# A change to a kernel

A Trainium2 kernel in Tile for eight cores. Each change is traced through the code before it is run; then its result is given, and at the end why.

## The inputs

From the reference program:

~~~python
D_MODEL = 1024
BATCH = 1
SEQ = 256
DEPTH = 4
N_MIXERS = 3
PLE_DIM = 256
D_FF = 4 * D_MODEL
EPS = 1e-6
NEG_INF = -1e30
S5_GROUP = 16
S5_GROUPS = D_MODEL // S5_GROUP
S5_STATE = 64
S5_CHUNK = 128
FOX_HEADS = 16
FOX_HEAD_DIM = D_MODEL // FOX_HEADS
FOX_IN = 3 * D_MODEL + FOX_HEADS
Q_BLOCK = 128
GLA_HEADS = 4
GLA_KD = D_MODEL // 2
GLA_VD = D_MODEL
GLA_DK = GLA_KD // GLA_HEADS
GLA_DV = GLA_VD // GLA_HEADS
GLA_RANK = 16
GLA_GATE_NORM = 16.0
GLA_CHUNK = 64
GLA_IN = 2 * GLA_KD + 2 * GLA_VD + GLA_RANK
N_A = (DEPTH + 2) // 3
N_B = (DEPTH + 1) // 3
N_C = DEPTH // 3
kernel_name = "hybrid_s5_fox_gla_trunk"
~~~

The reference program's inputs, by name, type and shape, before any split over the cores:

~~~text
x: bfloat16 [1, 256, 1024]
p: bfloat16 [4, 1, 256, 256]
norm_mix: bfloat16 [4, 1024]
norm_mlp: bfloat16 [4, 1024]
norm_ple: bfloat16 [4, 1024]
s5_w_in: bfloat16 [2, 1024, 1024]
s5_lam_re: bfloat16 [2, 64, 64]
s5_lam_im: bfloat16 [2, 64, 64]
s5_log_dt: bfloat16 [2, 64]
s5_b_re: bfloat16 [2, 64, 64, 16]
s5_b_im: bfloat16 [2, 64, 64, 16]
s5_c_re: bfloat16 [2, 64, 16, 64]
s5_c_im: bfloat16 [2, 64, 16, 64]
s5_d: bfloat16 [2, 1024]
s5_w_glu: bfloat16 [2, 1024, 2048]
s5_w_out: bfloat16 [2, 1024, 1024]
fox_w_in: bfloat16 [1, 1024, 3088]
fox_b_f: bfloat16 [1, 16]
fox_w_out: bfloat16 [1, 1024, 1024]
gla_w_in: bfloat16 [1, 1024, 3088]
gla_w_g2: bfloat16 [1, 16, 512]
gla_b_g: bfloat16 [1, 512]
gla_norm: bfloat16 [1, 1024]
gla_w_out: bfloat16 [1, 1024, 1024]
mlp_w1: bfloat16 [4, 1024, 4096]
mlp_w2: bfloat16 [4, 4096, 1024]
ple_proj: bfloat16 [4, 256, 1024]
ple_gate: bfloat16 [4, 1024, 1024]
final_norm: bfloat16 [1024]
~~~

## The kernel

This version passes the check below. Parts that the changes do not touch are left out, as marked.

~~~python
import heapq
import math
import concourse.bass as bass
from concourse import mybir
BF = mybir.dt.bfloat16
F32 = mybir.dt.float32
HF = mybir.dt.float16
ACT = mybir.ActivationFunctionType
ALU = mybir.AluOpType
AX = mybir.AxisListType
ALL = ("core_a", "core_b", "hbm")
D = 1024
EPS = 1e-6
L = 4
NCH = 128 // L
MAGIC = 12582912.0
# ... lines 17 to 21 left out
PI_IN = 3.1415925
# ... lines 23 to 60 left out
WINDOW, WARM = 3.4, 3000
LAT = 0.16
TABLES = {ACT.Exp: (0,), ACT.Tanh: (0, 11), ACT.Gelu_apprx_tanh: (11,), ACT.Softplus: (24,), ACT.Sin: (30,)}
class Fut:
    def __init__(self):
        self.set, self.v = False, None
class Task:
    def __init__(self, gen, t, bias):
# ... lines 69 to 75 stand in the diff
        self.n = math.prod(sh[1:])
        self.f32 = name == "matmul" and ins[-1].dtype == F32
        self.held = name == "matmul" and not kw.get("stop", True)
        self.sbuf16 = all(str(x.dtype) != str(F32) for x in list(outs) + list(ins))
        self.scaled = not isinstance(kw.get("scale", 1.0), (int, float)) or kw.get("bias") is not None
# ... lines 81 to 101 left out
        self.K, self.eng, self.k = K, eng, key
# ... lines 103 to 111 left out
class Kernel:
    def __init__(self, tc, ins, outs, cp, wp, rp, sp, pp):
        self.tc, self.nc, self.ins, self.out = tc, tc.nc, ins, outs[0]
        self.cp, self.wp, self.rp, self.sp, self.pp_ = cp, wp, rp, sp, pp
        self.hres = [None, None]
        self.W, self.pieces, self.chain = {}, [], []
        self.now, self.link = 0.0, 0.0
        self.side, self.uses, self.slots = False, {}, {}
        self.gens, self.futs = [], {}
        self.slot, self.rot, self.wr, self.rd = {}, {}, {}, {}
        self.free = dict.fromkeys(("pe", "dve", "act", "pool"), 0.0)
        self.actset, self.last_pe = None, None
        self.cols, self.warming = [], False
        nc = tc.nc
        E = self.e = type("Engines", (), {})()
        E.tensor, E.vector = Engine(self, nc.tensor, "pe"), Engine(self, nc.vector, "dve")
        E.scalar, E.gpsimd, E.sync = Engine(self, nc.scalar, "act"), Engine(self, nc.gpsimd, "pool"), nc.sync
    def spawn(self, gen, dt=0.0, bias=0.0):
        self.gens.append(Task(gen, self.now + dt, bias))
        return self.gens[-1]
    def loop(self):
        while self.gens:
            best = None
            for i, t in enumerate(self.gens):
                r = self.start_of(t)
                if r is None:
                    continue
                sticky = 0 if t is self.last_pe and isinstance(t.op, Op) and t.op.eng == "pe" else 1
# ... lines 140 to 146 stand in the diff
            _, t, s = best
            self.now = max(self.now, s - t.bias) if t.bias else max(self.now, s)
            self.step(t, s)
# ... lines 150 to 172 left out
    def ready(self, op):
# ... lines 174 to 177 left out
        for k in op.wk:
            e, end = self.wr.get(k, (None, 0.0))
            if e != op.eng:
                r = max(r, end + LAT)
            for e, end in self.rd.get(k, {}).items():
                if e != op.eng:
                    r = max(r, end + LAT)
        return r
# ... lines 186 to 192 stand in the diff
        if op.name == "send":
            self.free[op.eng] = s + 0.1
            b = max(s + 0.6, self.link)
            self.link = b + op.wire
            end = b + op.wire + 0.35
        else:
            self.free[op.eng] = end
        for k in op.rk:
            d = self.rd.setdefault(k, {})
            d[op.eng] = max(d.get(op.eng, 0.0), end if op.name != "send" else s + 1.2)
        for k in op.wk:
# ... lines 204 to 214 stand in the diff
    def key(self, ap):
        n = ap.name if isinstance(ap.name, str) else ap.name()
        return self.slot.get(n, n)
    def seen(self, tile, t):
        self.wr[self.key(tile[:])] = ("dma", t)
    def fut(self, *key):
        if key not in self.futs:
            self.futs[key] = Fut()
        return self.futs[key]
    def set(self, f, v=None):
# ... lines 225 to 230 stand in the diff
        self.slot[t[:].name] = f"{tag}#{n % bufs}"
        return t
    def bank(self, h, shape, dt=F32):
        return self.slotted(self.pp_, shape, dt, f"A{h}", 2, f"bank{h}")
    def sbank(self, shape, dt=F32):
        return self.slotted(self.pp_, shape, dt, "S", 1, "sbank")
    def side_lock(self):
        while self.side:
            yield 0.3
        self.side = True
    def wk(self, name, shape, dt=HF, bufs=1, tag=None):
        return self.slotted(self.sp, shape, dt, tag or name, bufs, name)
    def plan_w(self, name, src, kt, cols, step, tag=None, bufs=1):
# ... lines 244 to 246 left out
    def plan(self, name, shape, parts, tag=None, bufs=1):
        cell = {}
        def piece(i, last):
            def go(force):
# ... lines 251 to 257 left out
                ks, sub, src = parts[i]
# ... lines 259 to 274 left out
    def feed(self, n=1000, force=False):
        for _ in range(n):
            if not self.pieces:
                return
            ins = self.pieces[0](force)
            if ins is None:
                return
            self.pieces.pop(0)
            after = self.chain[-NDEPTH] if len(self.chain) >= NDEPTH else self.anchor
            if after is not None:
                self.tc.add_manual_dep(ins.ins, after.ins.name, SYNC, reason="pace the loads")
            self.chain.append(ins)
    anchor, wt = None, 0.0
    def w(self, name):
        while name not in self.W:
# ... lines 290 to 296 left out
    def plan_weights(self):
        ins, nc = self.ins, self.nc
        pid = nc.sync.partition_id()
        own = bass.ds(pid * 128, 128)
        def glu(j, nm):
            src = ins["s5_w_glu"][j].rearrange("(k p) (z c) -> p k z c", p=128, z=2)
            self.plan("glu" + nm, [128, 8, 2, 128],
                      [(slice(k, k + 2), z, src[:, k:k + 2, z, own]) for z in (1, 0) for k in range(0, 8, 2)], tag="glu")
        def mlp(l):
            self.plan_w(f"w1_{l}", ins["mlp_w1"][l], 8, 512, 1, tag="w1", bufs=2)
            self.plan(f"w2_{l}", [128, 4, 1024], [
                (k, slice(n, n + 512), ins["mlp_w2"][l].rearrange("(k p) f -> p k f", p=128)[:, k, n:n + 512])
                for k in range(4) for n in (0, 512)], tag="w2", bufs=2)
            self.plan(f"p{l}", [128, 2, 256], [(None, None, ins["p"][l, 0].rearrange("(h t) f -> t h f", h=2))], tag="p", bufs=2)
            self.plan_w(f"proj{l}", ins["ple_proj"][l], 2, 128, 2, tag="proj", bufs=2)
            self.plan_w(f"gate{l}", ins["ple_gate"][l], 8, 128, 2, tag="gate", bufs=2)
        self.plan_w("s5in0", ins["s5_w_in"][0], 8, 128, 2, tag="s5in")
        glu(0, "0")
        self.plan_w("s5out0", ins["s5_w_out"][0], 8, 128, 2, tag="s5out")
        mlp(0)
        fw = ins["fox_w_in"][0].rearrange("(k p) c -> p k c", p=128)
        self.plan("foxf", [128, 8, 2], [(None, None, fw[:, :, bass.ds(pid * 2 + 3 * D, 2)])])
        fq = ins["fox_w_in"][0][:, 0:3 * D].rearrange("(k p) (s c) -> p k s c", p=128, s=3)
        self.plan("foxqkv", [128, 8, 3, 128], [(slice(k, k + 2), s, fq[:, k:k + 2, s, own]) for s in range(3) for k in range(0, 8, 2)])
        self.plan_w("foxout", ins["fox_w_out"][0], 8, 128, 2)
        mlp(1)
        gw = ins["gla_w_in"][0].rearrange("(k p) c -> p k c", p=128)
        hd = pid // 2
        self.plan("glag", [128, 8, 16], [(None, None, gw[:, :, 3072:3088])])
        self.plan("glag2", [16, 128], [(None, None, ins["gla_w_g2"][0])])
        offs = (hd * 128, hd * 128 + 512, pid * 128 + 2048)
        self.plan("glaqkr", [128, 8, 3, 128], [(slice(k, k + 2), s, gw[:, k:k + 2, bass.ds(o, 128)])
                                               for s, o in enumerate(offs) for k in range(0, 8, 2)])
        offs = (pid * 128 + 1024, hd * 512 - pid * 128 + (1024 + 128))
        self.plan("glav", [128, 8, 2, 128], [(slice(k, k + 2), s, gw[:, k:k + 2, bass.ds(o, 128)])
                                             for s, o in enumerate(offs) for k in range(0, 8, 2)])
        self.plan_w("glaout", ins["gla_w_out"][0], 8, 128, 2)
        mlp(2)
        self.plan_w("s5in3", ins["s5_w_in"][1], 8, 128, 2, tag="s5in")
        glu(1, "3")
        self.plan_w("s5out3", ins["s5_w_out"][1], 8, 128, 2, tag="s5out")
        mlp(3)
    def run(self):
# ... lines 340 to 370 stand in the diff
                sy.dma_start(out=vrB[4:8, :], in_=ins["norm_ple"][:, :])
                sy.dma_start(out=vrB[8:9, :], in_=ins["final_norm"].rearrange("(o f) -> o f", o=1))
# ... lines 373 to 378 stand in the diff
            g.memset(ones_f[:], 1.0)
            idf = self.idf = cp.tile([128, 128], F32, name="idf")
            g.affine_select(idf[:], ones_f[:], pattern=[[1, 128]], compare_op=ALU.is_equal, fill=0.0, base=0, channel_multiplier=-1)
            self.ident = cp.tile([128, 128], BF, name="ident")
            v.tensor_copy(out=self.ident[:], in_=idf[:])
            self.idh = cp.tile([128, 128], HF, name="idh")
# ... lines 385 to 387 left out
            self.fill = cp.tile([128, 512], BF, name="fill")
            v.memset(self.fill[:], 1.0)
            self.mhalf = cp.tile([128, 1], F32, name="mhalf")
            v.memset(self.mhalf[:], -0.5)
            self.io5 = cp.tile([128, 5], F32, name="io5")
            for k in range(5):
# ... lines 394 to 407 stand in the diff
            self.msem = self.ssem = 0
            outs = [t[:] for r in self.ring + self.sring for t in r]
            with self.tc.collective(replica_groups=[list(range(8))], shared_outs=outs, sems=NMAIN + NSMALL) as cc:
                self.cc = cc
                self.S5 = [None, None]
# ... lines 413 to 423 stand in the diff
        for l in range(4):
            for nm in ("mix", "mlp", "ple"):
                print("vt", h, nm, l, round(self.now, 1))
                if h == 0:
                    self.set(self.fut("start", nm, l))
                if nm == "mlp":
                    yield from self.mlp_layer(l, h)
                elif nm == "ple":
                    yield from self.ple_layer(l, h)
                elif l == 1:
                    yield from self.fox_layer(h)
                elif l == 2:
                    yield from self.gla_layer(h)
                else:
                    yield from self.s5_layer(l // 3, l, h)
    def send(self, h, src, small=False, a2a=False):
# ... lines 440 to 448 left out
        def go():
# ... lines 450 to 455 left out
            inc = cc.remote_dma_broadcast_einops(dst[:], src, remote_sem=sem, **pat)
# ... lines 457 to 461 left out
    def send_h(self, h, hg, sq_src, want):
        H = yield from self.send(h, hg[:])
        N = {k: Fut() for k in ("ms", "rc", "rs")}
        self.spawn(self.norm(h, sq_src, want, N))
        self.H[h], self.N[h] = H, N
    H, N = [None, None], [None, None]
    def norm(self, h, new, want, N):
        nc = self.e
        sq = self.wk(f"sq{h}", [128, 128], BF)
        yield nc.scalar.activation(out=sq[:], in_=new[:], func=ACT.Square)
        ps = self.R[h][0:1, 1, :]
        yield self.mm(ps, self.ones[:, 0:1], sq[:], True, True)
        row = self.wk(f"row{h}", [1, 128], F32)
        yield nc.scalar.copy(out=row[:], in_=ps)
        parts = yield from self.send(h, row[:], small=True)
        ps = self.R[h][:, 1, 0:1]
        yield self.mm(ps, parts[:], self.ones_f[:8, 0:1], True, True)
        ms = self.wk(f"ms{h}", [128, 1], F32, bufs=2)
        yield nc.vector.tensor_scalar(out=ms[:], in0=ps, scalar1=SC * SC / D, scalar2=EPS * SC * SC, op0=ALU.mult, op1=ALU.add)
        self.set(N["ms"], ms)
        if "rc" in want or "rs" in want:
# ... lines 483 to 485 left out
            if "rs" in want:
                ps = yield from self.row_of(h, rc)
                self.set(N["rs"], ps)
    def row_of(self, h, rc):
        ps = self.R[h][:, 0, :]
# ... lines 491 to 495 left out
        yield v.scalar_tensor_tensor(out=hg[:], in0=ps, scalar=g, in1=self.hpg[h][:], op0=ALU.mult, op1=ALU.add)
        new = self.wk(f"hres{h}", [128, 128], F32, bufs=2)
        yield v.tensor_tensor(out=new[:], in0=ps, in1=self.hres[h][:], op=ALU.add)
# ... lines 499 to 503 left out
        yield self.e.scalar.activation(out=t[:], in_=(hres or self.hres[h])[:], func=ACT.Copy, scale=g)
        self.hpg[h] = t
    def startup_x(self):
        nc, cp = self.e, self.cp
        v = nc.vector
        ps = self.bank(0, [128, 2, 128], BF)
        for h in range(2):
            yield nc.tensor.transpose(ps[:, h, :], self.xo[:, h, :], self.ident[:])
        vps = self.bank(1, [128, 6], BF)
        yield nc.tensor.transpose(vps[:], self.vrA[:], self.ident[:6, :6])
        self.vA = cp.tile([128, 6], F32, name="vA")
        yield v.tensor_copy(out=self.vA[:], in_=vps[:])
        self.vAs = cp.tile([128, 6], F32, name="vAs")
        yield v.tensor_scalar(out=self.vAs[:], in0=vps[:], scalar1=SC, scalar2=None, op0=ALU.mult)
        self.gmix = lambda l: self.vAs[:, l:l + 1]
        self.s5d = lambda j: self.vA[:, 4 + j:5 + j]
        for h in range(2):
            hr = self.wk(f"hres{h}", [128, 128], F32, bufs=2)
            yield nc.scalar.copy(out=hr[:], in_=ps[:, h, :])
            self.hres[h] = hr
            hg = self.wk(f"hg{h}", [128, 128], bufs=2)
            ins = yield v.tensor_scalar(out=hg[:], in0=ps[:, h, :], scalar1=self.gmix(0), scalar2=None, op0=ALU.mult)
            yield from self.send_h(h, hg, hr, ("rs",))
            self.set(self.fut("x", h))
        self.rest_of_loads(ins)
    def late_consts(self):
        nc, cp = self.e, self.cp
# ... lines 531 to 535 left out
        yield v.tensor_copy(out=self.vB[:], in_=vps[:])
        self.vBs = cp.tile([128, 11], F32, name="vBs")
        yield v.tensor_scalar(out=self.vBs[:], in0=vps[:], scalar1=SC, scalar2=None, op0=ALU.mult)
# ... lines 539 to 542 left out
        yield v.tensor_scalar(out=self.gnh[:], in0=self.vB[:, 9:10], scalar1=0.5, scalar2=None, op0=ALU.mult)
        self.fbf = cp.tile([2, 1], F32, name="fbf")
        yield v.tensor_copy(out=self.fbf[:], in_=self.fb[:])
        self.side = False
# ... lines 547 to 552 left out
        yield g.tensor_copy(out=self.cmask[:], in_=m[:])
# ... lines 554 to 570 left out
    def ple_pre(self, l):
# ... lines 572 to 579 left out
        yield nc.scalar.copy(out=pT[:], in_=tp[:])
        ps = self.sbank([128, 2, 128])
# ... lines 582 to 585 left out
        yield nc.scalar.activation(out=pp[:], in_=ps[:], func=ACT.Copy, scale=0.5)
        self.side = False
        self.used(f"p{l}", f"p{l}", f"proj{l}", f"proj{l}")
        self.set(self.fut("pp", l), pp)
    def s5_params(self):
        nc, cp = self.e, self.cp
# ... lines 592 to 608 stand in the diff
        b5 = lambda t: t[:].unsqueeze(2).to_broadcast([128, 8, 5])
        io = self.io5[:].unsqueeze(1).to_broadcast([128, 8, 5])
# ... lines 611 to 650 stand in the diff
        a1, a2, a3, a4 = (cs(f"ca{i}", [128, 8]) for i in range(4))
        yield v.scalar_tensor_tensor(out=a1[:], in0=er, scalar=1.0, in1=LD[:, 0], op0=ALU.subtract, op1=ALU.mult)
        yield tt(v, a2[:], ei, LD[:, 1], ALU.mult)
        yield tt(v, a3[:], ei, LD[:, 0], ALU.mult)
# ... lines 655 to 666 stand in the diff
            u = self.wk("zu", [128, 2, 4, 16], F32, tag=f"zu{j}")
            w = self.wk("zw", [128, 2, 4, 16], F32, tag=f"zw{j}")
            B = lambda p: self.Braw[:, p, j]
            yield tt(e, u[:, 0], B(0), cb(a1), ALU.mult)
            yield tt(e, u[:, 1], B(1), cb(a1), ALU.mult)
            yield tt(e, w[:, 0], B(1), cb(a3), ALU.mult)
# ... lines 673 to 719 stand in the diff
            xtp = self.sbank([128, 4, 2, 128], HF) if j else self.bank(0, [128, 4, 2, 128], HF)
            for i in range(4):
                for p in range(2):
# ... lines 723 to 745 stand in the diff
        H, N = self.H[h], self.N[h]
        w = self.w(f"s5in{l}")
        ups = self.bank(h, [128, 128])
        for k in range(8):
            ins = yield self.mm(ups[:], w[:, k, :], H[:, k, :], k == 0, k == 7)
# ... lines 751 to 758 stand in the diff
        yield v.tensor_tensor(out=u[:], in0=us[:], in1=rs, op=ALU.mult)
        for r in range(4):
            q = slice(32 * r, 32 * r + 32)
            if r < 2:
# ... lines 763 to 773 stand in the diff
        for t in range(L):
            yield self.mm(yv[:, :, t:L], d["KD"][:, t, :], uv[:, :, 0:L - t], t == 0, False)
        cs = slice(NCH * h, NCH * h + NCH)
# ... lines 777 to 783 stand in the diff
        yield v.tensor_tensor(out=P1[:], in0=P1[:], in1=P2[:], op=ALU.add)
        if h == 1:
            yield self.fut("scan", l)
            prevR, prevS = self.fut("scan", l).v
# ... lines 788 to 794 stand in the diff
        yield v.tensor_tensor(out=D2[:, 0], in0=R[:, 1], in1=tab[:, 2, :, cs], op=ALU.mult)
        yield v.tensor_tensor(out=D2[:, 1], in0=R[:, 0], in1=tab[:, 3, :, cs], op=ALU.mult)
        yield v.tensor_tensor(out=D1[:], in0=R[:], in1=cosb, op=ALU.mult)
        S = self.wk(f"sS{h}", [128, 2, 4, NCH + 1])
# ... lines 799 to 802 left out
        yield v.tensor_tensor(out=S[:, :, :, 1:NCH + 1], in0=D1[:], in1=D2[:], op=ALU.add)
# ... lines 804 to 811 left out
        yield nc.scalar.activation(out=vv[:], in_=yps[:], func=ACT.Gelu_apprx_tanh)
# ... lines 813 to 822 left out
        yield v.tensor_scalar(out=t[:], in0=t[:], scalar1=0.5, scalar2=0.5, op0=ALU.mult, op1=ALU.add)
        zz = self.wk(f"zz{h}", [128, 128])
        yield v.tensor_tensor(out=zz[:], in0=zps[:, 0, :], in1=t[:], op=ALU.mult)
# ... lines 826 to 836 left out
    def mlp_layer(self, l, h):
        nc = self.e
        v = nc.vector
        H, N = self.H[h], self.N[h]
        if h == 0:
            self.spawn(self.ple_pre(l), 0.5, 0.3)
        w1, w2 = self.w(f"w1_{l}"), self.w(f"w2_{l}")
        a = self.wk(f"act{h}", [128, 4, 128])
        downs = [None, None]
        ups = [None, None]
        for m2 in range(2):
            ups[m2] = self.bank(h, [128, 2, 128])
# ... lines 849 to 855 stand in the diff
            yield v.tensor_tensor(out=a[:, 2 * m2:2 * m2 + 2, :], in0=r[:], in1=r[:], op=ALU.mult)
        for n in range(2):
            downs[n] = self.bank(h, [128, 4, 128])
# ... lines 859 to 872 stand in the diff
        ps = self.bank(h, [128, 128])
        for k in range(8):
            ins = yield self.mm(ps[:], R[:, k, :], self.idh[:], k == 0, k == 7)
        yield from self.residual(h, ps[:], self.gple(l), ("rs",))
    def ple_layer(self, l, h):
        nc = self.e
        v, g = nc.vector, nc.gpsimd
        H, N = self.H[h], self.N[h]
# ... lines 881 to 884 left out
        yield v.tensor_tensor(out=hpre[:], in0=self.hres[h][:], in1=pp, op=ALU.add)
        yield from self.pre_gain(h, gn, hpre)
        w = self.w(f"gate{l}")
        ps = self.bank(h, [128, 128])
# ... lines 889 to 892 left out
        yield nc.scalar.copy(out=gs[:], in_=ps[:])
        yield N["rs"]
        yield v.tensor_tensor(out=gs[:], in0=gs[:], in1=N["rs"].v, op=ALU.mult)
        t = self.wk(f"th{h}", [128, 128], F32)
        yield nc.scalar.activation(out=t[:], in_=gs[:], func=ACT.Tanh, scale=0.5)
        yield v.tensor_tensor(out=t[:], in0=t[:], in1=pp, op=ALU.mult)
        hg = self.wk(f"hg{h}", [128, 128], bufs=2)
        yield v.scalar_tensor_tensor(out=hg[:], in0=t[:], scalar=gn, in1=self.hpg[h][:], op0=ALU.mult, op1=ALU.add)
        new = self.wk(f"hres{h}", [128, 128], F32, bufs=2)
        yield v.tensor_tensor(out=new[:], in0=t[:], in1=hpre[:], op=ALU.add)
# ... lines 903 to 909 left out
        yield v.tensor_copy(out=ht[:], in_=tp[:])
        yield from self.send_h(h, ht, new, ("rc",))
        H, N = self.H[h], self.N[h]
# ... lines 913 to 915 left out
        yield v.tensor_scalar(out=o[:, 0:4, :], in0=H[:, 0:4, :], scalar1=rc[:], scalar2=None, op0=ALU.mult)
        yield nc.scalar.activation(out=o[:, 4:8, :], in_=H[:, 4:8, :], func=ACT.Copy, scale=rc[:])
        nc.sync.dma_start(out=self.out[0, h * 128:(h + 1) * 128, 0:512], in_=o[:, 0:4, :].rearrange("p a b -> p (a b)"))
        yield nc.scalar.dma_start(out=self.out[0, h * 128:(h + 1) * 128, 512:1024], in_=o[:, 4:8, :].rearrange("p a b -> p (a b)"))
    def fox_layer(self, h):
        nc, cp = self.e, self.cp
        v = nc.vector
        H, N = self.H[h], self.N[h]
# ... lines 924 to 927 left out
        kT, vt, F = self.fk, self.fv, self.fF
# ... lines 929 to 940 left out
        yield nc.scalar.copy(out=qs[:], in_=qk[:, 0:2, :])
        fs = self.wk(f"ffs{h}", [2, 128], F32)
        yield nc.scalar.copy(out=fs[:], in_=fps[0:2, :])
# ... lines 944 to 946 left out
        yield v.tensor_tensor(out=z[:], in0=fs[:], in1=rs[0:2, :], op=ALU.mult)
        yield v.tensor_scalar(out=z[:], in0=z[:], scalar1=self.fbf[:], scalar2=None, op0=ALU.add)
        e = self.wk(f"fe{h}", [2, 128], F32)
        yield nc.scalar.activation(out=e[:], in_=z[:], func=ACT.Softplus, scale=-1.0)
# ... lines 951 to 954 left out
        yield v.tensor_tensor(out=kT[:, tk], in0=qs[:, 1, :], in1=rs, op=ALU.mult)
        yield nc.scalar.activation(out=vt[:, h, :], in_=qk[:, 2, :], func=ACT.Copy, scale=rc[:])
# ... lines 957 to 966 left out
        yield v.tensor_tensor_scan(out=F[:, tk], data0=self.ones_f[0:2, :], data1=e[:],
                             initial=(0.0 if h == 0 else F[:, 127:128]), op0=ALU.mult, op1=ALU.add)
# ... lines 969 to 977 left out
        P = self.wk(f"fP{h}", [128, 2, 256])
# ... lines 979 to 981 left out
        yield v.reciprocal(out=ri[:], in_=sm[:])
# ... lines 983 to 989 left out
        yield nc.scalar.copy(out=PT[:, 0, 0:h + 1], in_=tp[:, 0, 0:h + 1])
        yield v.tensor_copy(out=PT[:, 1, 0:h + 1], in_=tp[:, 1, 0:h + 1])
# ... lines 992 to 997 left out
        yield v.tensor_copy(out=ob[:], in_=ops[:])
        X = yield from self.send(h, ob[:])
        yield from self.out_proj(h, "foxout", X, 1)
    def gla_layer(self, h):
        nc = self.e
        v, g = nc.vector, nc.gpsimd
        H, N = self.H[h], self.N[h]
# ... lines 1005 to 1009 left out
        yield nc.scalar.copy(out=gs[:], in_=gps[0:16, :])
# ... lines 1011 to 1015 left out
        yield nc.scalar.copy(out=qs[:], in_=qkr[:])
# ... lines 1017 to 1019 left out
        yield v.tensor_tensor(out=gl[:], in0=gs[:], in1=rs[0:16, :], op=ALU.mult)
        rsb = rs.unsqueeze(1).to_broadcast([128, 3, 128])
        yield v.tensor_tensor(out=qs[:], in0=qs[:], in1=rsb, op=ALU.mult)
# ... lines 1023 to 1029 left out
        yield v.tensor_scalar(out=z[:], in0=g2[:], scalar1=self.glab, scalar2=None, op0=ALU.add)
        yield nc.scalar.activation(out=z[:], in_=z[:], func=ACT.Softplus, scale=-1.0)
        bc = self.wk(f"gbc{h}", [128, 128], F32)
        yield v.tensor_tensor_scan(out=bc[:], data0=self.greset[:], data1=z[:], initial=0.0, op0=ALU.mult, op1=ALU.add)
# ... lines 1034 to 1103 left out
~~~

## The check

Each version is built for the chip and then run in the instruction-level simulator with its race detector on. The run must end, and the outputs must be finite and agree with the reference within bounds. A version can fail by a data race, a semaphore race, a deadlock, NaN or inf, wrong values, a read of memory that it has not written, or a refusal by the build. The simulator fills memory that was never written with NaN and refuses most reads of bytes that still belong to an earlier tile. Tile gives a tile its slot at its first write; tiles of one tag take their slots in the order in which the code first writes them, while other ready work may be reordered; a deadlock over slots is found when the kernel is built.

## Change 1, to the kernel above

~~~diff
--- before.py
+++ after.py
@@ -69,7 +69,7 @@
         self.gen, self.t, self.bias, self.op, self.begun = gen, t, bias, 0.0, False
 class Op:
     def __init__(self, K, eng, name, fn, outs, ins, kw):
-        self.eng, self.name, self.fn, self.kw = eng, name, fn, kw
+        self.eng, self.name, self.fn, self.kw, self.cls = eng, name, fn, kw, 1
         self.wk = [K.key(o) for o in outs]
         self.rk = [K.key(i) for i in ins]
         sh = (ins if name in ("tensor_reduce",) else outs)[0].shape
@@ -140,7 +140,7 @@
                 if sticky == 0 and r[0] <= self.free["pe"]:
                     key = (min(r[0], self.now), -1, 0, i)
                 else:
-                    key = (r[0] + t.bias, 0, r[1], i)
+                    key = (r[0] + t.bias, getattr(t.op, "cls", 1), r[1], i)
                 if best is None or key < best[0]:
                     best = (key, t, r[0])
             assert best is not None, "every generator waits"
@@ -186,7 +186,7 @@
     def issue(self, op, s):
         if op.eng == "pe":
             if s - self.free["pe"] > 0.5 and self.warming:
-                self.warm(0.6 * (s - self.free["pe"]))
+                self.warm(0.55 * (s - self.free["pe"]))
             self.cols = [c for c in self.cols if c[0] > s - 2 * WINDOW]
             self.cols.append((s, op.n))
         end = s + op.cost(self)
@@ -204,11 +204,10 @@
             self.wr[k] = (op.eng if op.name != "send" else "link", end)
         return op.fn()
     def pe_rate(self):
-        return 0.00045 if sum(c for t, c in self.cols if t > self.now - WINDOW) >= WARM else 0.00085
+        return 0.00052 if sum(c for t, c in self.cols if t > self.now - WINDOW) >= WARM else 0.00085
     def warm(self, gap):
-        n = 0
-        while gap > 0.3 + 0.25 * n and n < 8:
-            n += 1
+        c = sum(c for t, c in self.cols if t > self.now - WINDOW)
+        n = max(0, min(int(gap / (512 * self.pe_rate())), math.ceil((1.3 * WARM - c) / 512)))
         for _ in range(n):
             self.nc.tensor.matmul(self.spare[:], self.fill[:, 0:128], self.fill[:], start=True, stop=True, skip_group_check=True)
         self.cols.append((self.now, 512 * n))
@@ -225,6 +224,10 @@
         f.set, f.v = True, v
     def mm(self, out, lhsT, rhs, start, stop):
         return self.e.tensor.matmul(out, lhsT, rhs, start=start, stop=stop, skip_group_check=True)
+    def mm_low(self, *a):
+        op = self.mm(*a)
+        op.cls = 2
+        return op
     def slotted(self, pool, shape, dt, tag, bufs, name):
         t = pool.tile(shape, dt, tag=tag, bufs=bufs, name=name)
         n = self.rot[tag] = self.rot.get(tag, -1) + 1
@@ -340,31 +343,35 @@
         nc, cp, ins = self.nc, self.cp, self.ins
         sy, ac, g, v = nc.sync, nc.scalar, nc.gpsimd, nc.vector
         with self.tc.manual_schedule():
-            self.praw = cp.tile([128, 3, 2, 4], BF, name="praw")
-            sy.dma_start(out=self.praw[:, 0], in_=ins["s5_lam_re"].rearrange("j (r a) n -> (a n) j r", a=2))
-            dt = ins["s5_log_dt"].rearrange("j (r a) -> a j r", a=2)
-            for a in range(2):
-                ac.dma_start(out=self.praw[64 * a:64 * a + 64, 2], in_=dt[a:a + 1].to_broadcast([64, 2, 4]))
-            sy.dma_start(out=self.praw[:, 1], in_=ins["s5_lam_im"].rearrange("j (r a) n -> (a n) j r", a=2))
+            self.plam = cp.tile([128, 2, 2, 4], BF, name="plam")
+            self.pdt = cp.tile([128, 2, 4], BF, name="pdt")
             self.xo = cp.tile([128, 2, 128], BF, name="xo")
-            sy.dma_start(out=self.xo[:], in_=ins["x"][0].rearrange("(h t) f -> t h f", h=2))
             vrA = cp.tile([6, 128], BF, name="vrA")
             self.Braw = cp.tile([128, 2, 2, 4, 16], BF, name="Braw")
             self.Craw = cp.tile([128, 2, 2, 64], BF, name="Craw")
+            dt = ins["s5_log_dt"].rearrange("j (r a) -> a j r", a=2)
+            for a, e in enumerate((sy, ac)):
+                e.dma_start(out=self.pdt[64 * a:64 * a + 64], in_=dt[a:a + 1].to_broadcast([64, 2, 4]))
+            ac.dma_start(out=self.xo[:], in_=ins["x"][0].rearrange("(h t) f -> t h f", h=2))
+            for k, nm in enumerate(("s5_lam_re", "s5_lam_im")):
+                sy.dma_start(out=self.plam[:, k], in_=ins[nm].rearrange("j (r a) n -> (a n) j r", a=2))
+            self.plan_weights()
+            sy.dma_start(out=vrA[0:4, :], in_=ins["norm_mix"][:, :])
+            ac.dma_start(out=vrA[4:6, :], in_=ins["s5_d"][:, :])
+            self.feed(4)
             for pi, nm in enumerate(("s5_b_re", "s5_b_im")):
                 ac.dma_start(out=self.Braw[:, pi, 0], in_=ins[nm][0].rearrange("(r a) n c -> (a n) r c", a=2))
-            sy.dma_start(out=vrA[0:4, :], in_=ins["norm_mix"][:, :])
-            sy.dma_start(out=vrA[4:6, :], in_=ins["s5_d"][:, :])
             for pi, nm in enumerate(("s5_c_re", "s5_c_im")):
-                sy.dma_start(out=self.Craw[:, pi], in_=ins[nm].rearrange("j g c n -> (g c) j n"))
-            self.plan_weights()
-            self.feed(4)
+                ac.dma_start(out=self.Craw[:, pi], in_=ins[nm].rearrange("j g c n -> (g c) j n"))
+            for t, at in ((self.plam, 4.4), (self.pdt, 3.5), (self.xo, 4.2), (vrA, 4.8), (self.Braw, 8.0), (self.Craw, 9.0)):
+                self.seen(t, at)
+            self.seen(self.W["s5in0"], 8.0)
             vrB = cp.tile([11, 128], BF, name="vrB")
             fb = cp.tile([2, 1], BF, name="fb")
             self.vrA, self.vrB, self.fb = vrA, vrB, fb
             def rest(after):
                 self.anchor = after
-                self.feed(6)
+                self.feed(4)
                 for pi, nm in enumerate(("s5_b_re", "s5_b_im")):
                     sy.dma_start(out=self.Braw[:, pi, 1], in_=ins[nm][1].rearrange("(r a) n c -> (a n) r c", a=2))
                 sy.dma_start(out=vrB[0:4, :], in_=ins["norm_mlp"][:, :])
@@ -373,6 +380,8 @@
                 sy.dma_start(out=vrB[9:10, :], in_=ins["gla_norm"][:, :])
                 sy.dma_start(out=vrB[10:11, :], in_=ins["gla_b_g"][:, :])
                 sy.dma_start(out=fb[:], in_=ins["fox_b_f"].rearrange("o f -> f o"))
+                self.seen(vrB, self.now + 10.0)
+                self.seen(fb, self.now + 10.0)
                 self.feed()
             self.rest_of_loads = rest
             ones_f = self.ones_f = cp.tile([128, 128], F32, name="ones_f")
@@ -394,14 +403,24 @@
                 v.memset(self.io5[:, k:k + 1], float(k))
             self.ioc = cp.tile([128, 64], F32, name="ioc")
             g.iota(self.ioc[:], pattern=[[4, 64]], base=0, channel_multiplier=0, allow_small_or_imprecise_dtypes=True)
-            self.XB = cp.tile([128, 4, 2, 4, 2, 16], HF, name="XB")
-            g.memset(self.XB[:], 0.0)
+            junk = cp.tile([128, 1], F32, name="junk")
+            nc.scalar.activation(out=junk[:], in_=self.mhalf[:], func=ACT.Exp)
+            self.actset = 0
             self.CA = []
             for j in range(2):
                 t = cp.tile([128, 2, 5, 4, 2, 16], HF, name=f"CA{j}")
-                if j == 0:
-                    g.memset(t[:], 0.0)
+                (v if j == 0 else g).memset(t[:], 0.0)
                 self.CA.append(t)
+            self.U4 = []
+            for h in range(2):
+                t = cp.tile([128, 4, 128], HF, name=f"U4_{h}")
+                v.memset(t[:], 0.0)
+                self.U4.append(t)
+            self.XB = cp.tile([128, 4, 2, 4, 2, 16], HF, name="XB")
+            g.memset(self.XB[:], 0.0)
+            bm = self.bm = cp.tile([128, 4, 2, 16], F32, name="bmask")
+            g.affine_select(bm[:], ones_f[:].rearrange("p (r a c) -> p r a c", r=4, a=2), pattern=[[-32, 4], [-16, 2], [0, 16]], compare_op=ALU.is_ge, fill=0.0, base=0, channel_multiplier=1)
+            g.affine_select(bm[:], bm[:], pattern=[[32, 4], [16, 2], [0, 16]], compare_op=ALU.is_ge, fill=0.0, base=15, channel_multiplier=-1)
             self.ring = [[self.rp.tile([128, 8, 128], HF, name=f"rb{h}{i}") for i in range(NRING)] for h in range(2)]
             self.sring = [[self.rp.tile([8, 128], F32, name=f"sb{h}{i}") for i in range(NRING)] for h in range(2)]
             self.nx, self.ns = [0, 0], [0, 0]
@@ -413,11 +432,11 @@
                 self.spare = self.pp_.tile([128, 512], F32, name="spare")
                 self.warming = True
                 self.R = [self.pp_.tile([128, 4, 128], F32, name=f"rows{h}") for h in range(2)]
-                self.spawn(self.startup_x(), 4.6)
-                self.s5task = self.spawn(self.s5_params(), 3.5)
+                self.spawn(self.startup_x())
+                self.s5task = self.spawn(self.s5_params())
                 self.spawn(self.late_consts(), 10.0, 0.5)
                 for h in range(2):
-                    self.spawn(self.half(h), 4.0)
+                    self.spawn(self.half(h))
                 self.loop()
     def half(self, h):
         yield self.fut("x", h)
@@ -592,17 +611,13 @@
         v, g, ac = nc.vector, nc.gpsimd, nc.scalar
         cs = lambda nm, sh, dt=F32: cp.tile(sh, dt, name=nm)
         tt = lambda e, o, a, b, op: e.tensor_tensor(out=o, in0=a, in1=b, op=op)
-        raw = self.praw[:].rearrange("p k j r -> p k (j r)")
+        rdt = self.pdt[:].rearrange("p j r -> p (j r)")
+        rl = self.plam[:].rearrange("p k j r -> p k (j r)")
         dt = cs("s5dt", [128, 8])
-        yield ac.activation(out=dt[:], in_=raw[:, 2], func=ACT.Exp)
+        yield ac.activation(out=dt[:], in_=rdt, func=ACT.Exp)
         P = cs("s5P", [128, 2, 8])
-        yield v.tensor_copy(out=P[:], in_=raw[:, 0:2])
+        yield v.tensor_copy(out=P[:], in_=rl)
         lr, li = P[:, 0, :], P[:, 1, :]
-        sqs, den, LD = cs("c_sq", [128, 2, 8]), cs("c_den", [128, 8]), cs("c_ld", [128, 2, 8])
-        yield tt(v, sqs[:], P[:], P[:], ALU.mult)
-        yield tt(v, den[:], sqs[:, 0], sqs[:, 1], ALU.add)
-        yield v.reciprocal(out=den[:], in_=den[:])
-        yield tt(v, LD[:], P[:], den[:].unsqueeze(1).to_broadcast([128, 2, 8]), ALU.mult)
         lrdt, t0 = cs("lrdt", [128, 8]), cs("t0", [128, 8])
         yield tt(v, lrdt[:], lr, dt[:], ALU.mult)
         yield v.scalar_tensor_tensor(out=t0[:], in0=li, scalar=1.0 / TWO_PI, in1=dt[:], op0=ALU.mult, op1=ALU.mult)
@@ -611,40 +626,19 @@
         mg = cs("mg", [128, 8, 5])
         yield tt(v, mg[:], b5(lrdt), io, ALU.mult)
         yield ac.activation(out=mg[:], in_=mg[:], func=ACT.Exp)
-        def reduce(e, F, R):
-            yield e.tensor_scalar(out=R, in0=F, scalar1=MAGIC, scalar2=MAGIC, op0=ALU.add, op1=ALU.subtract)
-            yield tt(e, F, F, R, ALU.subtract)
         F5, R5 = cs("F5", [128, 2, 8, 5]), cs("R5", [128, 2, 8, 5])
         yield tt(v, F5[:, 0], b5(t0), io, ALU.mult)
         yield v.tensor_scalar(out=F5[:, 1], in0=F5[:, 0], scalar1=0.25, scalar2=None, op0=ALU.add)
-        yield from reduce(v, F5[:], R5[:])
+        yield from self.reduce(v, F5[:], R5[:])
         yield ac.activation(out=R5[:], in_=F5[:], func=ACT.Sin, scale=2 * PI_IN)
-        f0, rnd = cs("f0", [128, 8]), cs("rnd", [128, 8])
-        yield v.tensor_copy(out=f0[:], in_=t0[:])
-        yield from reduce(v, f0[:], rnd[:])
-        self.tabs, Fs = [], []
-        for j in range(2):
-            e = v if j == 0 else g
-            jr = slice(4 * j, 4 * j + 4)
-            F, R = cs(f"Ft{j}", [128, 2, 4, 64]), self.wk("Rt", [128, 2, 4, 64], F32) if j == 0 else None
-            yield tt(e, F[:, 0], f0[:, jr].unsqueeze(2).to_broadcast([128, 4, 64]),
-               self.ioc[:].unsqueeze(1).to_broadcast([128, 4, 64]), ALU.mult)
-            yield e.tensor_scalar(out=F[:, 1], in0=F[:, 0], scalar1=0.25, scalar2=None, op0=ALU.add)
-            if j == 0:
-                yield from reduce(e, F[:], R[:])
-            Fs.append((F, R))
-            self.tabs.append(cs(f"tab{j}", [128, 4, 4, 64]))
-        yield from self.side_lock()
-        ctp = self.sbank([128, 2, 2, 128], BF)
-        for p in range(2):
-            for j in range(2):
-                c2 = self.wk(f"c2{p}{j}", [128, 2, 64], BF, tag="c2", bufs=4)
-                yield ac.copy(out=c2[:], in_=self.Craw[:, p, j].unsqueeze(1).to_broadcast([128, 2, 64]))
-                yield nc.tensor.transpose(ctp[:, p, j, :], c2[:].rearrange("q a n -> q (a n)"), self.ident[:])
-        yield ac.activation(out=self.tabs[0][:, 1], in_=Fs[0][0][:, 0], func=ACT.Sin, scale=2 * PI_IN)
-        yield ac.activation(out=self.tabs[0][:, 0], in_=Fs[0][0][:, 1], func=ACT.Sin, scale=2 * PI_IN)
-        yield ac.activation(out=self.tabs[0][:, 2], in_=Fs[0][0][:, 0], func=ACT.Sin, scale=-2 * PI_IN)
-        E = cs("s5E", [128, 2, 8, 5])
+        sqs, den, LD = cs("c_sq", [128, 2, 8]), cs("c_den", [128, 8]), cs("c_ld", [128, 2, 8])
+        yield tt(v, sqs[:], P[:], P[:], ALU.mult)
+        yield tt(v, den[:], sqs[:, 0], sqs[:, 1], ALU.add)
+        yield v.reciprocal(out=den[:], in_=den[:])
+        yield tt(v, LD[:], P[:], den[:].unsqueeze(1).to_broadcast([128, 2, 8]), ALU.mult)
+        Z = self.Z = cs("s5Z", [128, 2, 8, 32], HF)
+        self.spawn(self.s5_tables(t0, mg), 0.0, 0.3)
+        E, Eh = cs("s5E", [128, 2, 8, 5]), cs("s5Eh", [128, 2, 8, 5], HF)
         yield tt(v, E[:, 0], R5[:, 1], mg[:], ALU.mult)
         yield tt(v, E[:, 1], R5[:, 0], mg[:], ALU.mult)
         er, ei = E[:, 0, :, 1], E[:, 1, :, 1]
@@ -655,12 +649,7 @@
         yield v.scalar_tensor_tensor(out=a4[:], in0=er, scalar=1.0, in1=LD[:, 1], op0=ALU.subtract, op1=ALU.mult)
         yield tt(v, a1[:], a1[:], a2[:], ALU.add)
         yield tt(v, a3[:], a3[:], a4[:], ALU.subtract)
-        Z = cs("s5Z", [128, 2, 8, 32])
-        for p in range(2):
-            for a in range(2):
-                ps = slice(64 * a, 64 * a + 64)
-                src = ctp[ps, p].rearrange("q j (r a c) -> q (j r) a c", r=4, a=2)[:, :, a, :]
-                yield ac.activation(out=Z[ps, p, :, 16:32], in_=src, func=ACT.Copy, scale=(1.0 if p == 0 else -1.0))
+        yield ac.copy(out=Eh[:], in_=E[:])
         def bbar(e, j):
             jr = slice(4 * j, 4 * j + 4)
             cb = lambda t: t[:, jr].unsqueeze(2).to_broadcast([128, 4, 16])
@@ -673,47 +662,37 @@
             yield tt(e, w[:, 1], B(0), cb(a3), ALU.mult)
             yield tt(e, Z[:, 0, jr, 0:16], u[:, 0], w[:, 0], ALU.subtract)
             yield tt(e, Z[:, 1, jr, 0:16], u[:, 1], w[:, 1], ALU.add)
+        def powers(j, part, n):
+            jr, c = slice(4 * j, 4 * j + 4), slice(16 * part, 16 * part + 16)
+            sh = [128, n, 4, 16]
+            T = [self.wk(f"s5T{i}", sh, HF, tag=f"T{i}{part}") for i in range(4)]
+            Eb = lambda p: Eh[:, p, jr, 0:n].rearrange("q r k -> q k r").unsqueeze(3).to_broadcast(sh)
+            Zb = lambda p: Z[:, p, jr, c].unsqueeze(1).to_broadcast(sh)
+            for i, (a, b) in enumerate(((0, 0), (1, 1), (0, 1), (1, 0))):
+                yield tt(g if (i == 3 and part and j == 0) else v, T[i][:], Eb(a), Zb(b), ALU.mult)
+            return T
         yield from bbar(v, 0)
-        self.side = False
-        bm = cs("bmask", [128, 4, 2, 16])
         for j in range(2):
             if j == 1:
                 self.s5task.bias = 0.5
-                F, R = Fs[1][0], self.wk("Rt", [128, 2, 4, 64], F32)
+                yield self.fut("tabs")
+                F, R = self.F1, self.wk("Rt", [128, 2, 4, 64], F32)
                 yield self.fut("start", "mlp", 0)
-                yield g.memset(self.CA[1][:], 0.0)
                 yield v.tensor_scalar(out=R[:], in0=F[:], scalar1=MAGIC, scalar2=MAGIC, op0=ALU.add, op1=ALU.subtract)
                 yield tt(v, F[:], F[:], R[:], ALU.subtract)
                 yield from bbar(v, 1)
                 yield self.fut("start", "mlp", 1)
-                for k, sl, sg in ((1, 0, 1), (0, 1, 1), (2, 0, -1)):
+                for k, sl, sg in ((1, 0, 1), (0, 1, 1), (2, 0, -1), (3, 0, 1)):
                     yield ac.activation(out=self.tabs[1][:, k], in_=F[:, sl], func=ACT.Sin, scale=sg * 2 * PI_IN)
             jr = slice(4 * j, 4 * j + 4)
             XB, CA = self.XB, self.CA[j]
-            sh = [128, 5, 4, 32]
-            T = [self.wk(f"s5T{i}", sh, F32, tag=f"T{i}") for i in range(4)]
-            Eb = lambda p: E[:, p, jr, :].rearrange("q r k -> q k r").unsqueeze(3).to_broadcast(sh)
-            Zb = lambda p: Z[:, p, jr, :].unsqueeze(1).to_broadcast(sh)
-            for i, (a, b) in enumerate(((0, 0), (1, 1), (0, 1), (1, 0))):
-                yield tt(g if (i == 3 and j == 0) else v, T[i][:], Eb(a), Zb(b), ALU.mult)
-            for a in range(2):
-                ps = slice(64 * a, 64 * a + 64)
-                if j == 1 and a == 0:
-                    yield self.fut("start", "mlp", 2)
-                e = v
-                yield tt(e, XB[ps, :, 0, :, a, :], T[0][ps, 0:4, :, 0:16], T[1][ps, 0:4, :, 0:16], ALU.subtract)
-                yield tt(v if j else g, CA[ps, 0, :, :, a, :], T[0][ps, :, :, 16:32], T[1][ps, :, :, 16:32], ALU.add)
-                yield tt(e, XB[ps, :, 1, :, a, :], T[2][ps, 0:4, :, 0:16], T[3][ps, 0:4, :, 0:16], ALU.add)
-                yield tt(v, CA[ps, 1, :, :, a, :], T[2][ps, :, :, 16:32], T[3][ps, :, :, 16:32], ALU.subtract)
-            if j == 0:
-                yield g.memset(bm[:], 1.0)
-                yield g.affine_select(bm[:], bm[:], pattern=[[-32, 4], [-16, 2], [0, 16]], compare_op=ALU.is_ge, fill=0.0, base=0, channel_multiplier=1)
-                yield g.affine_select(bm[:], bm[:], pattern=[[32, 4], [16, 2], [0, 16]], compare_op=ALU.is_ge, fill=0.0, base=15, channel_multiplier=-1)
-                self.U4 = []
-                for h in range(2):
-                    t = cs(f"U4_{h}", [128, 4, 128], HF)
-                    yield g.memset(t[:], 0.0)
-                    self.U4.append(t)
+            halves = [slice(64 * a, 64 * a + 64) for a in range(2)]
+            T = yield from powers(j, 0, 4)
+            if j == 1:
+                yield self.fut("start", "mlp", 2)
+            for a, ps in enumerate(halves):
+                yield tt(v, XB[ps, :, 0, :, a, :], T[0][ps], T[1][ps], ALU.subtract)
+                yield tt(v, XB[ps, :, 1, :, a, :], T[2][ps], T[3][ps], ALU.add)
             XT = cs(f"XT{j}", [128, 4, 2, 128], HF)
             if j == 1:
                 yield from self.side_lock()
@@ -723,23 +702,82 @@
                     yield nc.tensor.transpose(xtp[:, i, p, :], XB[:, i, p].rearrange("q r a c -> q (r a c)"), self.idh[:])
             if j == 1:
                 yield ac.copy(out=XT[:], in_=xtp[:])
+                self.side = False
+            else:
+                yield ac.copy(out=XT[:, 0:2], in_=xtp[:, 0:2])
+                yield v.tensor_copy(out=XT[:, 2:4], in_=xtp[:, 2:4])
+            self.S5[j] = dict(XT=XT, mag=mg[:, jr, 4], tab=self.tabs[j])
+            self.set(self.fut("s5x", j))
+            if j == 0:
+                yield self.fut("tabs")
+            T = yield from powers(j, 1, 5)
+            for a, ps in enumerate(halves):
+                yield tt(v if j else g, CA[ps, 0, :, :, a, :], T[0][ps], T[1][ps], ALU.add)
+                yield tt(v, CA[ps, 1, :, :, a, :], T[2][ps], T[3][ps], ALU.subtract)
+            if j == 1:
+                yield from self.side_lock()
             kp = self.sbank([128, 4, 128]) if j else self.bank(1, [128, 4, 128])
             for p in range(2):
                 yield self.mm(kp[:].rearrange("q t c -> q (t c)"), XB[:, 0, p].rearrange("q r a c -> q (r a c)"),
-                        CA[:, p, 0:4].rearrange("q k r a c -> q (k r a c)"), p == 0, p == 1)
-            if j == 0:
-                yield ac.copy(out=XT[:], in_=xtp[:])
+                              CA[:, p, 0:4].rearrange("q k r a c -> q (k r a c)"), p == 0, p == 1)
             KD = cs(f"KD{j}", [128, 4, 128], HF)
-            yield tt(v, KD[:], kp[:], bm[:].rearrange("q r a c -> q (r a c)").unsqueeze(1).to_broadcast([128, 4, 128]), ALU.mult)
+            yield tt(v, KD[:], kp[:], self.bm[:].rearrange("q r a c -> q (r a c)").unsqueeze(1).to_broadcast([128, 4, 128]), ALU.mult)
             yield v.scalar_tensor_tensor(out=KD[:, 0, :], in0=self.ident[:], scalar=self.s5d(j), in1=KD[:, 0, :], op0=ALU.mult, op1=ALU.add)
             if j == 1:
                 self.side = False
-            M0 = cs(f"M0{j}", [128, 2, 4, NCH])
-            yield g.tensor_copy(out=M0[:], in_=mg[:, jr, 4:5].unsqueeze(1).to_broadcast([128, 2, 4, NCH]))
-            yield g.memset(M0[:, :, :, 0:1], 0.0)
-            yield ac.copy(out=self.tabs[j][:, 3], in_=self.tabs[j][:, 1])
-            self.S5[j] = dict(KD=KD, XT=XT, CA=CA, M0=M0, mag=mg[:, jr, 4], tab=self.tabs[j])
-            self.set(self.fut("s5", j), None)
+                M0 = self.M0[1]
+                yield g.tensor_copy(out=M0[:], in_=mg[:, jr, 4:5].unsqueeze(1).to_broadcast([128, 2, 4, NCH]))
+                yield g.memset(M0[:, :, :, 0:1], 0.0)
+            self.S5[j].update(KD=KD, CA=CA, M0=self.M0[j])
+            self.set(self.fut("s5", j))
+    def reduce(self, e, F, R):
+        yield e.tensor_scalar(out=R, in0=F, scalar1=MAGIC, scalar2=MAGIC, op0=ALU.add, op1=ALU.subtract)
+        yield e.tensor_tensor(out=F, in0=F, in1=R, op=ALU.subtract)
+    def s5_cpart(self):
+        nc = self.e
+        yield from self.side_lock()
+        ctp = self.sbank([128, 2, 2, 128], BF)
+        for p in range(2):
+            for j in range(2):
+                c2 = self.wk(f"c2{p}{j}", [128, 2, 64], BF, tag="c2", bufs=4)
+                yield nc.scalar.copy(out=c2[:], in_=self.Craw[:, p, j].unsqueeze(1).to_broadcast([128, 2, 64]))
+                yield nc.tensor.transpose(ctp[:, p, j, :], c2[:].rearrange("q a n -> q (a n)"), self.ident[:])
+        for p in range(2):
+            for a in range(2):
+                ps = slice(64 * a, 64 * a + 64)
+                src = ctp[ps, p].rearrange("q j (r a c) -> q (j r) a c", r=4, a=2)[:, :, a, :]
+                yield nc.scalar.activation(out=self.Z[ps, p, :, 16:32], in_=src, func=ACT.Copy, scale=(1.0 if p == 0 else -1.0))
+        self.side = False
+    def s5_tables(self, t0, mg):
+        nc, cp = self.e, self.cp
+        v, g, ac = nc.vector, nc.gpsimd, nc.scalar
+        cs = lambda nm, sh, dt=F32: cp.tile(sh, dt, name=nm)
+        f0, rnd = cs("f0", [128, 8]), cs("rnd", [128, 8])
+        yield v.tensor_copy(out=f0[:], in_=t0[:])
+        yield from self.reduce(v, f0[:], rnd[:])
+        self.M0 = [cs(f"M0{j}", [128, 2, 4, NCH]) for j in range(2)]
+        self.tabs, Fs = [], []
+        for j in range(2):
+            jr = slice(4 * j, 4 * j + 4)
+            e = g
+            F = cs(f"Ft{j}", [128, 2, 4, 64])
+            yield e.tensor_tensor(out=F[:, 0], in0=f0[:, jr].unsqueeze(2).to_broadcast([128, 4, 64]),
+                                  in1=self.ioc[:].unsqueeze(1).to_broadcast([128, 4, 64]), op=ALU.mult)
+            yield e.tensor_scalar(out=F[:, 1], in0=F[:, 0], scalar1=0.25, scalar2=None, op0=ALU.add)
+            if j == 0:
+                R = self.wk("Rt", [128, 2, 4, 64], F32)
+                yield from self.reduce(v, F[:], R[:])
+            Fs.append(F)
+            self.tabs.append(cs(f"tab{j}", [128, 4, 4, 64], HF))
+            if j == 0:
+                for k, sl, sg in ((1, 0, 1), (0, 1, 1), (2, 0, -1), (3, 0, 1)):
+                    yield ac.activation(out=self.tabs[0][:, k], in_=F[:, sl], func=ACT.Sin, scale=sg * 2 * PI_IN)
+                self.F1 = None
+                self.spawn(self.s5_cpart(), 0.0, 0.1)
+                yield g.tensor_copy(out=self.M0[0][:], in_=mg[:, 0:4, 4:5].unsqueeze(1).to_broadcast([128, 2, 4, NCH]))
+                yield g.memset(self.M0[0][:, :, :, 0:1], 0.0)
+        self.F1 = Fs[1]
+        self.set(self.fut("tabs"))
     def s5_layer(self, j, l, h):
         nc = self.e
         v, g = nc.vector, nc.gpsimd
@@ -751,8 +789,6 @@
         self.used(f"s5in{l}")
         us = self.wk(f"us{h}", [128, 128], F32)
         yield nc.scalar.copy(out=us[:], in_=ups[:])
-        yield self.fut("s5", j)
-        d = self.S5[j]
         yield N["rs"]
         rs = N["rs"].v
         U4, u = self.U4[h], self.wk(f"u{h}", [128, 128])
@@ -763,11 +799,14 @@
                 yield nc.scalar.copy(out=U4[q, r, :], in_=u[q, :])
             else:
                 yield v.tensor_copy(out=U4[q, r, :], in_=u[q, :])
+        yield self.fut("s5x", j)
+        d = self.S5[j]
         inc = self.bank(h, [128, 2, 4, NCH])
         U4v = U4[:].rearrange("p r (c i) -> p r c i", i=L)
         for p in range(2):
             for i in range(L):
                 yield self.mm(inc[:, p], d["XT"][:, L - 1 - i, p, :], U4v[:, :, :, i], i == 0, i == L - 1)
+        yield self.fut("s5", j)
         yps = self.bank(h, [128, 128])
         yv = yps[:].rearrange("p (c j) -> p c j", j=L)
         uv = u[:].rearrange("p (c j) -> p c j", j=L)
@@ -777,7 +816,7 @@
         tab = d["tab"]
         sh = [128, 2, 4, NCH]
         cosb = tab[:, 0, :, cs].unsqueeze(1).to_broadcast(sh)
-        P1, P2 = self.wk(f"sP1{h}", sh, F32), self.wk(f"sP2{h}", sh, F32)
+        P1, P2 = self.wk(f"sP1{h}", sh), self.wk(f"sP2{h}", sh)
         yield v.tensor_tensor(out=P1[:], in0=inc[:], in1=cosb, op=ALU.mult)
         yield v.tensor_tensor(out=P2[:, 0], in0=inc[:, 1], in1=tab[:, 1, :, cs], op=ALU.mult)
         yield v.tensor_tensor(out=P2[:, 1], in0=inc[:, 0], in1=tab[:, 2, :, cs], op=ALU.mult)
@@ -788,7 +827,7 @@
             cy = self.wk("s5cy", [128, 2, 4], F32)
             yield v.tensor_tensor(out=cy[:], in0=prevR[:, :, :, NCH - 1], in1=d["mag"].unsqueeze(1).to_broadcast([128, 2, 4]), op=ALU.mult)
             yield v.tensor_tensor(out=P1[:, :, :, 0], in0=P1[:, :, :, 0], in1=cy[:], op=ALU.add)
-        R = self.wk(f"sR{h}", sh, F32)
+        R = self.wk(f"sR{h}", sh)
         fl = lambda t: t[:].rearrange("p a r c -> p (a r c)")
         yield v.tensor_tensor_scan(out=fl(R), data0=fl(d["M0"]), data1=fl(P1), initial=0.0, op0=ALU.mult, op1=ALU.add)
         D1, D2 = P1, P2
@@ -849,7 +888,7 @@
             for m in range(2):
                 mt = 2 * m2 + m
                 for k in range(8):
-                    ins = yield self.mm(ups[m2][:, m, :], w1[:, k, mt * 128:(mt + 1) * 128], H[:, k, :], k == 0, k == 7)
+                    ins = yield self.mm_low(ups[m2][:, m, :], w1[:, k, mt * 128:(mt + 1) * 128], H[:, k, :], k == 0, k == 7)
         for m2 in range(2):
             r = self.wk(f"relu{h}", [128, 2, 128], bufs=2)
             yield nc.scalar.activation(out=r[:], in_=ups[m2][:], func=ACT.Relu)
@@ -859,14 +898,13 @@
         for ks in ((0, 1), (2, 3)):
             for n in range(2):
                 for k in ks:
-                    ins = yield self.mm(downs[n][:].rearrange("p a b -> p (a b)"), a[:, k, :], w2[:, k, n * 512:(n + 1) * 512], k == 0, k == 3)
+                    ins = yield self.mm_low(downs[n][:].rearrange("p a b -> p (a b)"), a[:, k, :], w2[:, k, n * 512:(n + 1) * 512], k == 0, k == 3)
         yield N["ms"]
         rs2 = self.wk(f"rs2{h}", [128, 1], F32)
         yield v.reciprocal(out=rs2[:], in_=N["ms"].v[:])
         pt = self.wk(f"part{h}", [128, 8, 128])
-        for n in range(2):
-            yield nc.scalar.activation(out=pt[:, 4 * n:4 * n + 2, :], in_=downs[n][:, 0:2, :], func=ACT.Copy, scale=rs2[:])
-            yield v.tensor_scalar(out=pt[:, 4 * n + 2:4 * n + 4, :], in0=downs[n][:, 2:4, :], scalar1=rs2[:], scalar2=None, op0=ALU.mult)
+        yield nc.scalar.activation(out=pt[:, 0:4, :], in_=downs[0][:], func=ACT.Copy, scale=rs2[:])
+        yield v.tensor_scalar(out=pt[:, 4:8, :], in0=downs[1][:], scalar1=rs2[:], scalar2=None, op0=ALU.mult)
         self.used(f"w1_{l}", f"w2_{l}")
         yield from self.pre_gain(h, self.gple(l))
         R = yield from self.send(h, pt[:], a2a=True)
~~~

### Trace

1. Hunks in order.
   - `Op` gains `cls`, and the loop key uses it.
   - `warm` and `pe_rate` get new counts, and `mm_low` is new.
   - Loads: `praw` splits into `plam` and `pdt`. Queues change, `seen` calls are added, and `feed(6)` becomes `feed(4)`.
   - Setup adds `junk` and moves both `CA` memsets, `U4` and `bm` into setup. Spawn times become 0.
   - `s5_params`: `Eh` and `Z` become fp16. `powers` uses tags T{i}0 and T{i}1. Future `s5x` comes before `s5`.
   - `s5_cpart` and `s5_tables` are new tasks. `tab` becomes fp16.
   - `s5_layer` waits `s5x`, then `s5`. P1, P2 and R become fp16.
   - MLP: `mm_low`, and one evacuation per bank.

2. Scheduler. `getattr(t.op, "cls", 1)` covers floats and Futs. `mm_low` sets `cls` on the Op that the matmul wrapper returns, and every caller yields it. Only the choice among ready tasks changes. In `warm`, with gap 0.55 and rate 0.00085, int(0.55/0.435)=1. With c=0, the second term is ceil(3900/512)=8, so n=1. With c=6000 the second term is negative and max gives 0. The matmuls write `spare`, as before.

3. Loads. `pdt[64*a:64*a+64]` for a=0 and 1 covers 128 partitions, and `plam[:, k]` for k=0 and 1 covers both parts. The reads `rdt` and `rl` use the same (j r) order of 8 columns. Does `self.W["s5in0"]` exist at the `seen` call? The plan has 8 k in steps of 2, so 4 pieces, and `feed(4)` precedes it. The line that fills `W` is left out, but the count fits. `rest` then feeds 4 instead of 6, and `self.feed()` takes the remainder. The DMA queue changes leave data order to Tile's dependencies.

4. Setup. `junk` reads `mhalf` after its memset. `bm` reads `ones_f` (128 columns = 4·2·16), filled above, and the second select is in place on the same partitions. `U4` is zeroed before the tasks run. Each half writes only the diagonal quadrants, so the zeros survive to layer 3. The old wait on `s5` before the `U4` writes guarded creation in `s5_params`, and creation in setup replaces it.

5. PSUM. A0 twice, A1 twice, S, spare and two R tiles make 8 banks. `xtp` is 4·2·128·2 = 2048 bytes, `ctp` is 1024, `kp` is 2048. All fit a bank.

6. Can tag A1 lock up? Half 1 may now create `inc` after `s5x`, then `kp = self.bank(1)` comes from the parameter task, then half 1 creates `yps` after `s5`. At that point `inc` still has its P1 reads ahead. Two slots hold `inc` and `kp`. `kp`'s only readers, ending with the `KD` multiply, are emitted before `self.set(self.fut("s5", j))`, so its slot is free at `yps`'s first write. The slot allocator draws from free slots, so `yps` takes `kp`'s. The helper key `n % bufs` would name the other slot, but it only steers time estimates. A strictly rotating pool would make `yps` wait here for `inc`'s P1 reads and could then deadlock, so some risk stays.
   For A0, `xtp` is read by both copies before `s5x`. `inc0` and `yps0` follow, with `xtp` and `ups` already released.

7. `self.tabs[j]` is read in `self.S5[j] = dict(...)` for j=0 before `yield self.fut("tabs")`. Has it been appended? The table task needs three small Vector ops, two Pool ops of 256 elements and two Vector ops. The parameter task meanwhile waits for `Braw` (8.0), then does 8 bbar ops, 4 power ops, 4 XB ops, 8 transposes and 2 copies. The append comes several microseconds earlier in model time.

8. Who writes `Z[..., 16:32]` before `powers(0, 1, 5)` reads it? Only `s5_cpart`, spawned without any future. `yield self.fut("tabs")` waits for `s5_tables`, not for that task. Previously the copies stood inline, so this order now rests on estimated time.
   - cpart: spawned after the fourth Sin, roughly 9.5 to 10.5. It has four copies, four transposes and four Scalar copies, ending near 12 to 13.
   - Reader: bbar from about 8 to 9.3, powers to 10.5, XB to 12, transposes and XT copies to about 13.5, plus the Pool work behind `tabs`.
   The reader comes later, with a thin margin.

9. The side lock could break that margin. `late_consts` starts at 10.0 with bias 0.5, and vrB is marked `self.now + 10.0`. If it held the lock while waiting for vrB, `s5_cpart` would spin and the read in step 8 would meet unwritten columns. Where `late_consts` takes the lock is left out (531 to 535). cpart's key of about 10 plus 0.1 competes with 10.5. This stays open as a possible G, not shown.

10. Other futures. The j=1 part waits on `tabs`, then on mlp starts 0, 1 and 2, all set by half 0 without needing `s5` of j=1. Layer 3 waits on `s5x` and `s5` for j=1, whose part depends only on start mlp 2, so no cycle forms. The lock is released after the XT copy and taken again before `kp`. `update` adds KD, CA and M0 to the same dict that the halves hold, after which `s5` is set. XB is rewritten for j=1 after j=0's `kp` matmuls.

11. Tables. `F1` is F for j=1, written by Pool and reduced later with MAGIC, as before. Sin slots 1, 0, 2, 3 fill all four. Slot 3 equals slot 1, matching the former copy. `M0[0]` is written in the table task before `tabs`, `M0[1]` in the parameter task before `s5`.

12. Shapes and precision. Part 0 uses n=4, matching XB's four powers; part 1 uses n=5, matching CA's five. T shapes [128,n,4,16] match the slices, and the four products and their signs are unchanged. Vector computes in fp32, so fp16 storage rounds at about 5e-4. CA and XB were fp16 already. R in fp16 rounds only the stored scan output. Values are normalised activations and sines, so overflow is not indicated.

13. MLP evacuation: Scalar reads `downs[0]` and Vector reads `downs[1]`, different banks. `pt` 0:4 and 4:8 are covered fully. The old split had both engines in one bank.

14. Forecast. Futures, slots and values close on the printed lines. The riskiest new access is the read of `Z[:, :, jr, 16:32]` in `powers(0, 1, 5)`. Only emission order closes it: the last of cpart's `nc.scalar.activation(out=self.Z[ps, p, :, 16:32]` is expected before the XT copies end. If it failed, it would be as a read of unwritten memory. A slot deadlock on A1 is the second risk. A pass is the likelier result.

Verdict before the run: it passes the check (chance of passing: 64 in 100).

### Result

The version read memory that it had not written, or went out of bounds.

~~~text
concourse.bass_interp.WorkerFailure: Worker process crashed during simulation: 1 (exit code 1), 2 (exit code 1), 3 (exit code 1), 4 (exit code 1), 5 (exit code 1), 6 (exit code 1), 7 (exit code 1), 8 (exit code 1)
Worker 1 raised RuntimeError: Attempt to read data for sbuf tensor s5Z_378 (id: 82) accessed memory that's uninitialized
(The other workers' errors are in this exception's `raised`, and on stderr.)
~~~

## Trying a fix

Step 8 found this: `s5Z_378` (id 82, worker 1's line) is `Z`. `powers(0, 1, 5)` likely reads columns 16:32 before `s5_cpart` writes them, because `tabs` does not cover that task. A future set after its last copy must gate that read.

~~~diff
--- before.py
+++ after.py
@@ -711,4 +711,5 @@
             if j == 0:
                 yield self.fut("tabs")
+            yield self.fut("cpart")
             T = yield from powers(j, 1, 5)
             for a, ps in enumerate(halves):
@@ -749,4 +750,5 @@
                 yield nc.scalar.activation(out=self.Z[ps, p, :, 16:32], in_=src, func=ACT.Copy, scale=(1.0 if p == 0 else -1.0))
         self.side = False
+        self.set(self.fut("cpart"))
     def s5_tables(self, t0, mg):
         nc, cp = self.e, self.cp
~~~

All four copies into `Z[ps, p, :, 16:32]` are now emitted before the products that read them, so the dependency is recorded. `s5_cpart` waits only for the side lock, whose printed holders do not wait for `s5`, so no cycle is seen. `kp` may move later against `inc` and `yps` on tag A1, but its last read still precedes `s5`. The fp16 scan values, never compared so far, are the other risk. Chance of passing: 80 in 100.

The patched version passed the check.

The pass confirms that `s5Z` was the only fault the check met; the values agreed, though no chip ran it. It cures the fault: the products over columns 16:32 wait until all four Z copies are emitted. At j = 1 the wait is already met and orders nothing new. Given up is emitting the part-1 products ahead of `s5_cpart`, which was never valid. No other place needs mending for this fault.

## Why change 1 failed

The deciding rule comes from the language: Tile tracks dependencies through tile access history, so a read emitted before its write gets no producer, and the later write is only ordered behind it. Before the change the Z copies stood inline in `s5_params`, ahead of the products. A chip would be harmed too: by the code, the product would take whatever bytes SBUF held into CA and KD.

The trace in hindsight. Step 8 found the exact access, then closed it with estimated times: "The reader comes later, with a thin margin." The loop does emit by estimated start, but most of the lines that compute costs and start times are left out, so times guessed by hand could not settle which generator emits first. Its conclusion was false: the run shows a read of `s5Z` before its write. The message names no columns, but `bbar` writes columns 0:16 earlier in the reader's own generator, and gating only the read of columns 16:32 made the version pass. Its own sentence, that `tabs` "waits for `s5_tables`, not for that task", was the finding. `s5_cpart` must emit 12 operations after taking a lock.

Step 9 showed a further way to delay the writer and left it "open", though step 8 already lacked an ordering line. Step 14 said "Only emission order closes it" and then expected the order that step 8 had guessed.

Step 7 also rests on timing: `self.tabs[j]` is read before `yield self.fut("tabs")`. The patched version keeps that line, and its run passed. Step 7 also miscounts: `bbar` emits six operations, four products and two combinations, not eight. Step 1 overstates two points: the memset of `CA[0]` was already in setup and only changes engine, and `late_consts` keeps its spawn time of 10.0. The slot deadlock feared in step 6 did not occur: the failing version reached simulation, and the patched version, with the same bank code, passed. The recounts in steps 2 and 5 hold.

To carry over. When inline writes move into a spawned generator, look for code that puts the emission of the last write before that of the first read, such as a future set after the one and awaited before the other. Times in the scheduler's clock that are guessed by hand do not replace it, since Tile makes a read depend only on writes already emitted.
